# A change to a kernel

A Trainium2 kernel in raw Bass. Each change is traced through the code before it is run; then its result is given, and at the end why.

## The inputs

From the reference program:

~~~python
D_MODEL = 1024
BATCH = 1
SEQ = 256
DEPTH = 2
CHUNK = 64
Q_BLOCK = 128
EPS = 1e-6
SB_HEAD_DIM = 64
SB_WIDTH = D_MODEL // 2
SB_HEADS = SB_WIDTH // SB_HEAD_DIM
CONV_WIDTH = D_MODEL // 2
CONV_KERNEL = 31
EVEN_IN = 3 * SB_WIDTH + 2 * CONV_WIDTH
EVEN_MIX = SB_WIDTH + CONV_WIDTH
DIFF_HEAD_DIM = 64
DIFF_HEADS = D_MODEL // (2 * DIFF_HEAD_DIM)
DIFF_V_DIM = 2 * DIFF_HEAD_DIM
DIFF_QK_WIDTH = DIFF_HEADS * 2 * DIFF_HEAD_DIM
ODD_IN = 2 * DIFF_QK_WIDTH + DIFF_HEADS * DIFF_V_DIM
ODD_MIX = DIFF_HEADS * DIFF_V_DIM
ALIBI_MAX_EXP = 8.0
N_GROUPS = 4
EXPERTS_PER_GROUP = 8
N_EXPERTS = N_GROUPS * EXPERTS_PER_GROUP
TOP_K = 2
D_EXPERT = D_MODEL // 2
MOE_BLOCK = 256
N_EVEN = (DEPTH + 1) // 2
N_ODD = DEPTH // 2
kernel_name = "hybrid_stickbreak_conformer_diffattn_hmoe"
~~~

The reference program's inputs, by name, type and shape:

~~~text
x: float32 [1, 256, 1024]
c: float32 [1, 1024]
w_ada: float32 [2, 1024, 6144]
b_ada: float32 [2, 6144]
mix_norm_g: float32 [2, 1024]
ffn_norm_g: float32 [2, 1024]
even_w_in: float32 [1, 1024, 2560]
conv_b_glu: float32 [1, 1024]
conv_dw: float32 [1, 31, 512]
conv_dw_b: float32 [1, 512]
conv_ln_g: float32 [1, 512]
conv_ln_b: float32 [1, 512]
even_w_out: float32 [1, 1024, 1024]
odd_w_in: float32 [1, 1024, 3072]
qk_norm_q: float32 [1, 64]
qk_norm_k: float32 [1, 64]
lambda_q1: float32 [1, 64]
lambda_k1: float32 [1, 64]
lambda_q2: float32 [1, 64]
lambda_k2: float32 [1, 64]
diff_sub_g: float32 [1, 128]
odd_w_out: float32 [1, 1024, 1024]
moe_w_group: float32 [2, 1024, 4]
moe_b_group: float32 [2, 4]
moe_w_router: float32 [2, 1024, 32]
moe_b_router: float32 [2, 32]
moe_w_gate: float32 [2, 32, 1024, 512]
moe_w_up: float32 [2, 32, 1024, 512]
moe_w_down: float32 [2, 32, 512, 1024]
~~~

## The kernel

This version passes the check below. Parts that the changes do not touch are left out, as marked.

~~~python
import math
from contextlib import ExitStack
import concourse.bass as bass
from concourse import mybir
P = 128
F32 = mybir.dt.float32
BF16 = mybir.dt.bfloat16
I32 = mybir.dt.int32
U32 = mybir.dt.uint32
ALU = mybir.AluOpType
ACT = mybir.ActivationFunctionType
AX = mybir.AxisListType
# ... lines 13 to 17 left out
def build_trunk(nc, x, c, w_ada, b_ada, mix_norm_g, ffn_norm_g, even_w_in, conv_b_glu, conv_dw, conv_dw_b,
# ... lines 19 to 23 left out
    KD = D // P
# ... lines 25 to 27 left out
    HD = 64
# ... lines 29 to 36 left out
    EP = NE // WIDE
    SLOT2 = 64
    EP2 = NE // 2
    ROUNDS = -(-(S - SLOT) // SLOT2)
    LAM0 = 0.8 - 0.6 * math.exp(-0.3)
    QSCALE = HD ** -0.5
    NL = 8 + NE
    HALF = 512
    RING = 4
    ADA_FIRST = 6
    UNROLL = 2
    QUARTER = KD * F // 4
    ctx = ExitStack()
    with ctx:
        def sb(name, shape, dt=F32):
            return ctx.enter_context(nc.sbuf_tensor(name, shape, dt))
        def sem(name):
            return ctx.enter_context(nc.semaphore(name))
        RINGT = sb("weight_ring", [P, RING, 8 * 1024])
        X = sb("x_tokens", [P, TB, D])
# ... lines 57 to 62 stand in the diff
        BADA = sb("ada_bias", [P, 12, KD])
        CCOL = sb("cond_cols", [P, 3, KD])
        IDENT = sb("ident", [P, P])
        NEGS = sb("neg_tri_and_one", [P, 2, P])
        NEGTRI, NEGONE = NEGS[:, 0, :], NEGS[:, 1, :]
        ONES = sb("ones", [P, P])
        BEFORE = sb("before", [P, P], BF16)
        ALL = sb("all_ones", [P, P], BF16)
        HEADSUM = sb("head_sum", [P, P])
        SLOTNO = sb("slot_number", [P, P])
        EXPNO = sb("expert_number", [P, NE])
        GRPNO = sb("group_of_expert", [P, NE])
        NDIST = sb("neg_distance", [P, 3 * P])
        CV1 = sb("conv_taps", [P, TAPS * CB])
        CV2 = sb("small_cols", [P, 32])
        EPSC = CV2[:, 31:32]
        WR = sb("router_w", [P, 2, KD, NL])
        RB = sb("router_b", [P, 2, NL])
# ... lines 81 to 101 left out
        def part_of(at, *shape, dt=F32):
            n = math.prod(shape)
            words = n if dt == F32 else n // 2
            v = U[:, at:at + words]
# ... lines 106 to 149 left out
        TMPB = part_of(9472, TB, P)
        TMPC = part_of(9728, TB, P)
        PS = ctx.enter_context(nc.psum_tensor("psum", [P, 8, 512], F32))
        slab_in = [sem(f"slab_in_{i}") for i in range(RING)]
        rest_in = [sem(f"rest_in_{i}") for i in range(RING)]
        cond_in = sem("cond_in")
        x_in = sem("x_in")
        norm_in = [sem("norm_in_0"), sem("norm_in_1")]
        router_in = sem("router_in")
        router_packed = sem("router_packed")
        rows_in = sem("rows_in")
        vectors_in = sem("vectors_in")
        gate_bias_in = sem("gate_bias_in")
        pool_step = sem("pool_step")
        consts_ready = sem("consts_ready")
        dve_step = sem("dve_step")
        act_step = sem("act_step")
        cond_exp = sem("cond_exp")
# ... lines 168 to 173 stand in the diff
        rows_turned = sem("rows_turned")
        cols_ready = sem("cols_ready")
        norm_stat = sem("norm_stat")
        xn_ready = sem("xn_ready")
        xn_turned = sem("xn_turned")
        h_dve = sem("h_dve")
        h_act = sem("h_act")
        proj_done = sem("proj_done")
        qkv_out = sem("qkv_out")
        glu_out = sem("glu_out")
        glu_exp = sem("glu_exp")
        z_ready = sem("z_ready")
        softlog = sem("softlog")
        fail_sum_in = sem("fail_sum_in")
        fails_masked = sem("fails_masked")
        logs_ready = sem("logs_ready")
        logs_min = sem("logs_min")
        probs_exp = sem("probs_exp")
# ... lines 192 to 207 left out
        qk_rstd = sem("qk_rstd")
# ... lines 209 to 238 left out
        xt_dve = sem("xt_dve")
        xt_act = sem("xt_act")
        first_quarters = sem("first_quarters")
        last_quarters = sem("last_quarters")
        gate_done = sem("gate_done")
        up_done = sem("up_done")
        tanh_done = sem("tanh_done")
        t1_done = sem("t1_done")
        hidden_ready = sem("hidden_ready")
        hidden_turned = sem("hidden_turned")
        hiddenT_ready = sem("hiddenT_ready")
        weights_turned = sem("weights_turned")
        weightsT_ready = sem("weightsT_ready")
        down_done = sem("down_done")
        y_ready = sem("y_ready")
        combined = sem("combined")
        x_added = sem("x_added")
        slot_step = sem("slot_step")
        more = [{n: sem(f"more{L}_{n}") for n in ("slabs", "slots", "dve", "gathered", "gate", "tanh", "up", "turned",
# ... lines 258 to 274 stand in the diff
                      ada(7, 1), ada(4, 3), ("even_out", 0, 0, wout_done, 4), ada(5, 2)]
        mid_slabs = [("odd_in", 0, 1, proj_done, 26), ("odd_in", 1, 3, proj_done, 34), ("odd_in", 2, 0, proj_done, 38),
                     ada(8, 2), ada(9, 1), ada(10, 3), ("odd_out", 0, 0, wout_done, 8), ada(11, 2)]
        TURNS = [(1, 3, 0, 2), (1, 3, 0, 2)]
        MOE0 = [len(head_slabs), len(head_slabs) + 6 * EP + len(mid_slabs)]
        MID0 = MOE0[0] + 6 * EP
        assert (6 * UNROLL) % RING == 0 and EP % UNROLL == 0
        GROUP = 6 * UNROLL // RING
        ADDS = 4 * (EP + 1) + 1
        SPOT = ([slab[2] for slab in head_slabs] + list(TURNS[0]) * (6 * EP // RING)
                + [slab[2] for slab in mid_slabs] + list(TURNS[1]) * (6 * EP // RING))
        def place(n):
            return RINGT[:, SPOT[n], :]
        def landed(n):
            return 16 * SPOT[:n + 1].count(SPOT[n])
        def occupant(n):
            return max(m for m in range(n) if SPOT[m] == SPOT[n])
        def slab_index(kind, arg):
            for n, s in enumerate(head_slabs):
                if s[:2] == (kind, arg):
                    return n
            for n, s in enumerate(mid_slabs):
                if s[:2] == (kind, arg):
                    return MID0 + n
# ... lines 299 to 309 left out
        def wide(n, cols=1024):
            return place(n)[:, 0:KD * cols].rearrange("p (k n) -> p k n", k=KD)
        def pair_slab(n):
            return place(n).rearrange("p (e n) -> p e n", e=2)
        def quarter(n, half):
            return place(n)[:, half * WIDE * QUARTER:(half + 1) * WIDE * QUARTER].rearrange("p (e n) -> p e n", e=WIDE)
# ... lines 316 to 334 left out
        def _(sp):
            def load_fixed(n, kind, arg):
                if kind == "ada":
                    src = ada_src[arg // 6, :, :, (arg % 6) * D:(arg % 6 + 1) * D]
                    dst = wide(n)
                elif kind in ("even_in", "odd_in"):
# ... lines 341 to 343 left out
                    dst = wide(n, cols)
                else:
                    src, dst = out_srcs[kind], wide(n)
                first = ADA_FIRST if kind == "ada" else KD // 2
                sp.dma_start(dst[:, 0:first], src[:, 0:first]).then_inc(slab_in[SPOT[n]], 16)
                sp.dma_start(dst[:, first:KD], src[:, first:KD]).then_inc(rest_in[SPOT[n]], 16)
            LAST = 6 * EP - 2
            def load_unit(L, k, half, quad):
                n = MOE0[L] + k
                src = (gate_src, up_src, down_src)[k % 6 // 2]
                sp.dma_start(pair_slab(n)[:, half:half + 1, :],
                             src[L, :, bass.ds(quad * WIDE + (k % 2 * 2 + half), 1), :]).then_inc(
                    (slab_in, rest_in)[half][SPOT[n]], 16)
            def load_quarter(L, k, half):
                n = MOE0[L] + k
                at = (2 * (k % 2) + half) * QUARTER
                src, quad = (gate_src, 0) if k < 2 else (down_src, EP - 1)
                sp.dma_start(quarter(n, half), src[L, :, quad * WIDE:(quad + 1) * WIDE, at:at + QUARTER]).then_inc(
                    (slab_in, rest_in)[half][SPOT[n]], 16)
            def load_experts(L):
                for k in range(RING):
# ... lines 365 to 368 left out
                    for half in range(2):
                        if k < 2:
                            load_quarter(L, k, half)
                        else:
                            load_unit(L, k, half, 0)
                for k in range(2):
                    for half in range(2):
                        if k + half < 2:
                            sp.wait_ge(first_quarters, 3 * L + 2 * k + half + 1)
                        else:
                            sp.wait_ge(gate_done, EP * L + 1)
                        load_unit(L, k + RING, half, 0)
                def follow(turn, k):
                    sp.wait_ge(*slab_free(k % 6 // 2, turn * UNROLL + (EP * L + k // 6 + 1)))
                    for half in range(2):
                        load_unit(L, k + RING, half, turn * UNROLL + (k + RING) // 6)
# ... lines 385 to 391 left out
                for k in range(LAST - RING, LAST + 2 - RING):
                    sp.wait_ge(*slab_free(k % 6 // 2, EP * (L + 1)))
                    for half in range(2):
                        load_quarter(L, k + RING, half)
            sp.dma_start(CCOL[:, 0, :], c.rearrange("o (p k) -> p (o k)", k=KD)).then_inc(cond_in, 16)
# ... lines 397 to 423 left out
            for u in range(4):
                h, t = divmod(u, 2)
                sp.wait_ge(x_added, 2 * ADDS - 4 + u + 1)
                sp.dma_start(out[0, t * P:(t + 1) * P, h * HALF:(h + 1) * HALF],
                             X[:, t, h * HALF:(h + 1) * HALF]).then_inc(out_stored, 16)
            sp.wait_ge(out_stored, 16 * 4)
        @block.gpsimd
        def _(pool):
# ... lines 432 to 437 left out
            for t, v in ((IDENT, 0.0), (NEGTRI, -1.0), (NEGONE, -1.0), (ONES, 1.0), (ALL, 1.0), (BEFORE, 1.0),
# ... lines 439 to 461 left out
            def keep_past(tile, i, ready, done):
                pool.wait_ge(ready, i + 1)
                for h in range(2):
                    for at in (0, 2 * P):
                        v = tile[:, i % 2, h, at:at + P]
                        g.affine_select(out=v, in_=v, compare_op=ALU.is_gt, fill=0.0, base=0,
                                        pattern=[[1, P]], channel_multiplier=-1).then_inc(done, 1)
            for half in ((0, 1), (2, 3)):
                for i in half:
                    keep_past(SPe, i, fail_sum_in, fails_masked)
                for i in half:
# ... lines 473 to 482 left out
        def _(act):
# ... lines 484 to 505 left out
            a.activation(CCOL[:, 1, :], CCOL[:, 1, :], ACT.Exp, scale=-1.0).then_inc(cond_exp, 1)
# ... lines 507 to 513 left out
            def mixed_statistics(L, t):
                for h in range(2):
                    act.wait_ge(x_mixed, 4 * L + 2 * t + h + 1)
                    link(a.activation(XN[:, t, 4 * h:4 * h + 4, :].rearrange("p k q -> p (k q)"), X[:, t, h * HALF:(h + 1) * HALF],
# ... lines 518 to 526 left out
            def modulate(stage, t):
                act.wait_ge(ada_ready, 3 * stage + 2)
# ... lines 529 to 534 left out
            def copy_partials(n):
                act.wait_ge(ada_summed, sums_by(n))
                a.copy(PART[:, PART_SLOT[n], :], PS[:, ADA_BANK[n], 0:256]).then_inc(ada_copied, 1)
# ... lines 538 to 570 left out
            for u in range(8, 18):
                take_projection(u)
                if u in (10, 13):
                    copy_partials({10: 2, 13: 6}[u])
# ... lines 575 to 598 left out
            copy_partials(7)
# ... lines 600 to 610 left out
            def moe(L):
# ... lines 612 to 625 left out
                copy_partials(6 * L + 5)
# ... lines 627 to 671 left out
            for u in range(20):
# ... lines 673 to 678 left out
                if 1 <= u <= 16:
# ... lines 680 to 683 left out
                    link(a.activation(RSo[w % 2][:, :], PS[:, 4 + w % 2, 0:S], ACT.Ln, scale=1.0 / HD, bias=EPSC[:, 0:1]))
                    a.activation(RSo[w % 2][:, :], RSo[w % 2][:, :], ACT.Exp, scale=-0.5).then_inc(qk_rstd, 1)
                if u >= 18:
                    exps(u - 18)
                    act.wait_ge(proj_done, 18 + u + 1)
                if u >= 16:
                    v = u - 16
                    a.copy(Vo[:, v // 2, (v % 2) * HALF:(v % 2 + 1) * HALF], PS[:, 6 + u % 2, :]).then_inc(v_out, 1)
            def out_rstd(h):
                act.wait_ge(o_mean, h + 1)
                if h:
                    act.wait_ge(o_out, h)
                link(a.activation(RSo[0][:, :], PS[:, 7, 0:S], ACT.Ln, scale=1.0 / P, bias=EPSC[:, 0:1]))
                a.activation(RSo[0][:, :], RSo[0][:, :], ACT.Exp, scale=-0.5).then_inc(o_rstd, 1)
            for h in range(NH):
                act.wait_ge(diff_turned, h + 1)
                a.copy(PTo[:, :], PS[:, 2, 0:3 * P]).then_inc(diffT_ready, 1)
                if h:
# ... lines 702 to 709 stand in the diff
            moe(1)
        @block.vector
        def _(dve):
            v = nc.vector
            steps = [0]
            def link(ins):
                steps[0] += 1
                ins.then_inc(dve_step, 1)
                dve.wait_ge(dve_step, steps[0])
            dve.wait_ge(cond_in, 16)
            v.tensor_scalar(CCOL[:, 1, :], CCOL[:, 0, :], SIGMOID_FLOOR, None, ALU.max).then_inc(cond_negated, 1)
            dve.wait_ge(cond_exp, 1)
            link(v.tensor_scalar(CCOL[:, 1, :], CCOL[:, 1, :], 1.0, None, ALU.add))
            link(v.reciprocal(CCOL[:, 2, :], CCOL[:, 1, :]))
            link(v.tensor_tensor(CCOL[:, 1, :], CCOL[:, 0, :], CCOL[:, 2, :], ALU.mult))
            v.tensor_copy(CREP[:, :, :], CCOL[:, 1, :].unsqueeze(2).broadcast_to([P, KD, 32])).then_inc(cond_in_place, 1)
            def take_modulation(n):
                L, j = divmod(n, 6)
                st = 2 * L + j // 3
                if j % 3 < 2:
                    if n in COPIED:
                        dve.wait_ge(ada_copied, copies_by(n))
                        sums, picked = PART[:, PART_SLOT[n], :], PART[:, 0, :].rearrange("p (k q) -> p k q", k=KD)
                    else:
                        dve.wait_ge(ada_summed, sums_by(n))
                        sums, picked = PS[:, ADA_BANK[n], 0:256], PICK
                    link(v.tensor_tensor(picked.rearrange("p k q -> p q k"), sums.rearrange("p (q k) -> p q k", k=KD),
                                         OWN[:, :].unsqueeze(2).broadcast_to([P, 32, KD]), ALU.mult))
                    link(v.tensor_reduce((SHIFT, SCALE)[j % 3][:, st, :], picked, AX.X, ALU.add))
                if j in (0, 3):
                    v.tensor_tensor(SHIFT[:, st, :], SHIFT[:, st, :], BADA[:, n, :], ALU.add).then_inc(ada_ready, 1)
                elif j in (1, 4):
                    link(v.tensor_tensor(SCALE[:, st, :], SCALE[:, st, :], BADA[:, n, :], ALU.add))
                    v.scalar_tensor_tensor(out=SCALE[:, st, :], in0=SCALE[:, st, :], scalar=1.0, in1=GAIN[:, st, :],
                                           op0=ALU.add, op1=ALU.mult).then_inc(ada_ready, 1)
                else:
                    dve.wait_ge(ada_joined, n // 3 + 1)
                    row = GATE[:, j // 3, :]
                    if L == 0:
                        dve.wait_ge(vectors_in, 16 * N_VECTORS)
                    else:
                        dve.wait_ge(gate_bias_in, 32)
                    link(v.tensor_tensor(row[:, 0:HALF], PS[:, 6, :], row[:, 0:HALF], ALU.add))
                    v.tensor_tensor(row[:, HALF:D], PS[:, ADA_BANK[n], :], row[:, HALF:D], ALU.add).then_inc(ada_ready, 1)
# ... lines 754 to 757 left out
            def modulate(stage, t):
                dve.wait_ge(ada_ready, 3 * stage + 2)
# ... lines 760 to 765 left out
            def add_mixed(L, t):
                dve.wait_ge(ada_ready, 9 if L else 3)
                for h in range(2):
# ... lines 769 to 771 left out
                    link(v.tensor_tensor(y, y, GATE[:, 0, h * HALF:(h + 1) * HALF], ALU.mult))
                    xs = X[:, t, h * HALF:(h + 1) * HALF]
# ... lines 774 to 779 left out
            take_modulation(0)
# ... lines 781 to 783 left out
            take_modulation(1)
# ... lines 785 to 801 left out
            def conv_taps(lo, hi):
                for j in range(lo, hi):
# ... lines 804 to 831 left out
            take_modulation(2)
# ... lines 833 to 835 left out
            take_modulation(3)
# ... lines 837 to 841 left out
            take_modulation(4)
# ... lines 843 to 883 left out
            def moe(L):
                stage = 2 * L + 1
                for t in range(TB):
                    add_mixed(L, t)
                    if t == 0:
                        dve.wait_ge(router_packed, 2)
                        dve.wait_ge(ada_ready, 3 * stage + 2)
# ... lines 891 to 955 left out
                def add_combined(done):
                    for u in range(4):
                        h, t = divmod(u, 2)
                        dve.wait_ge(combined, done + u + 1)
                        xs = X[:, t, h * HALF:(h + 1) * HALF]
# ... lines 961 to 964 left out
                dve.wait_ge(ada_summed, sums_by((5, 11)[L]))
# ... lines 966 to 976 left out
                take_modulation(6 * L + 5)
                dve.wait_ge(ada_ready, 6 * (L + 1))
                if L == 0:
                    dve.wait_ge(norm_in[1], 16 * 3)
                    take_modulation(6)
                    take_modulation(7)
                with dve.Fori(0, EP // UNROLL) as i:
                    for j in range(UNROLL):
# ... lines 985 to 1009 left out
                        for h in range(2):
                            dve.wait_ge(down_done, n * 2 + (h + 1))
                            v.tensor_tensor(YS[:, h * HALF:(h + 1) * HALF], PS[:, 6 + h, :],
                                            GATE[:, 1, h * HALF:(h + 1) * HALF], ALU.mult).then_inc(y_ready, 1)
# ... lines 1014 to 1017 left out
                with dve.If(count > SLOT):
                    v.tensor_scalar(RANK[:, :, :], RANK[:, :, :], float(SLOT2 - SLOT), None, ALU.add).then_inc(m["dve"], 1)
                    with dve.Fori(0, ROUNDS) as r:
                        at = r * (per_round + per_pair * EP2) + 1
                        dve.wait_ge(m["dve"], at)
                        v.tensor_scalar(RANK[:, :, :], RANK[:, :, :], -float(SLOT2), None, ALU.add).then_inc(m["dve"], 1)
                        for n, f in enumerate(slot_positions()):
                            dve.wait_ge(m["dve"], at + n + 1)
                            f().then_inc(m["dve"], 1)
                        dve.wait_ge(m["dve"], at + 7)
                        v.tensor_copy(CNT[:, :], CNT[:, :]).then_inc(m["dve"], 1)
                        with dve.Fori(0, EP2) as q:
# ... lines 1030 to 1057 left out
                                                   in0=T1[:, :].rearrange("p (q k) -> p q k", k=KF), scalar=0.5,
                                                   in1=PS[:, 1, :].rearrange("p (q k) -> p q k", k=KF),
                                                   op0=ALU.mult, op1=ALU.mult).then_inc(m["dve"], 1)
                            dve.wait_ge(m["down"], step * 2 + 2)
                            for h in range(2):
                                v.tensor_tensor(YS[:, h * HALF:(h + 1) * HALF], PS[:, 6 + h, :],
                                                GATE[:, 1, h * HALF:(h + 1) * HALF], ALU.mult).then_inc(m["dve"], 1)
                            for u in range(4):
                                t, h = divmod(u, 2)
                                dve.wait_ge(m["combined"], step * 4 + (u + 1))
                                xs = X[:, t, h * HALF:(h + 1) * HALF]
                                v.tensor_tensor(xs, PS[:, u, :], xs, ALU.add).then_inc(m["added"], 1)
                    dve.wait_ge(m["added"], 4 * EP2 * ROUNDS)
            moe(0)
            v.tensor_copy(CREP1[:, :, :], CCOL[:, 1, :].unsqueeze(2).broadcast_to([P, KD, 32])).then_inc(cond_in_place, 1)
            for t in range(TB):
                normalise(2, t)
            for t in range(TB):
                modulate(2, t)
# ... lines 1077 to 1087 stand in the diff
                if h >= 2:
                    dve.wait_ge(diff_ready, 2 * (h - 1))
                for cc in range(2):
                    for t in range(TB):
                        at = slice(t * P, (1 + 2 * t) * P)
                        k = 2 * cc + t
                        ins = v.tensor_tensor_reduce(SCo[:, h % 2, cc, at], PS[:, cc, at], BIAS[:, h % 2, at],
                                                     1.0, LOWEST, ALU.add, ALU.max, STo[:, h % 2, k:k + 1])
                link(ins)
                v.tensor_scalar(STo[:, h % 2, 4:8], STo[:, h % 2, 0:4], -1.0, None, ALU.mult).then_inc(scores_max, 1)
            def head_out(h):
                dve.wait_ge(o_rstd, h + 1)
# ... lines 1100 to 1105 stand in the diff
                st = STo[:, h % 2, :]
                link(v.reciprocal(st[:, 12:16], st[:, 8:12]))
                v.tensor_scalar(st[:, 16:18], st[:, 14:16], LAM[:, 5:6], None, ALU.mult)
                if h >= 1:
                    dve.wait_ge(diff_turned, h)
                for t in range(TB):
                    at = slice(t * P, (1 + 2 * t) * P)
                    ins = v.tensor_scalar(SCo[:, h % 2, 0, at], SCo[:, h % 2, 0, at], st[:, 12 + t:13 + t], None, ALU.mult)
                link(ins)
                for t in range(TB):
                    at = slice(t * P, (1 + 2 * t) * P)
                    v.scalar_tensor_tensor(out=PRo[:, at], in0=SCo[:, h % 2, 1, at], scalar=st[:, 16 + t:17 + t],
                                           in1=SCo[:, h % 2, 0, at], op0=ALU.mult, op1=ALU.add).then_inc(diff_ready, 1)
                if h - 1 in fills1:
                    take_modulation(fills1[h - 1])
                if h + 2 < NH:
                    biased(h + 2)
                if h:
                    head_out(h - 1)
            head_out(NH - 1)
            moe(1)
        @block.tensor
        def _(pe):
            def mm(out_, lhsT, rhs, first, last, **kw):
                return pe.matmul(out_, lhsT, rhs, start=first, stop=last, **kw)
            def slab_ready(n):
                pe.wait_ge(slab_in[SPOT[n]], landed(n))
            def rest_ready(n):
                pe.wait_ge(rest_in[SPOT[n]], landed(n))
            def modulation_sums(n, lo=0, hi=KD):
# ... lines 1136 to 1147 stand in the diff
                        rest_ready(s)
                    for g in range(4):
# ... lines 1150 to 1155 stand in the diff
                if n == 2:
                    pe.wait_ge(cols_ready, 2)
                for g in range(4):
                    bank, at = (6, ADA_BANK[n])[g // 2], 256 * (g % 2)
                    ins = mm(PS[:, bank, at:at + 256], IDENT[:, 32 * g:32 * g + 1].broadcast_to([P, P]), PART[:, PART_SLOT[n], :],
                             True, True, skip_group_check=True)
                ins.then_inc(ada_joined, 1)
            def small_columns():
                pe.wait_ge(rows_in, 16 * N_ROWS)
                pe.transpose(PS[:, 6, 0:TAPS * CB], CROW[0:TAPS * CB, 0, :], IDENT[0:TAPS * CB, 0:TAPS * CB]).then_inc(rows_turned, 1)
                pe.transpose(PS[:, 6, P:P + 23], CROW[0:23, 1, :], IDENT[0:23, 0:23]).then_inc(rows_turned, 1)
            def turn_xn(stage, t):
                if stage % 2:
                    pe.wait_ge(x_mixed, 4 * (stage // 2) + 2 * t + 2)
                    src = X[:, t, :].rearrange("p (q k) -> p k q", k=KD)
                else:
                    pe.wait_ge(xn_ready, 2 * stage + t + 1)
                    src = XN[:, t]
# ... lines 1174 to 1180 left out
            def project_T(bank, w, cols, first_of=None, tiles=range(KD)):
                for k in tiles:
                    if first_of is not None and k == KD // 2:
                        rest_ready(first_of)
                    ins = mm(PS[:, bank, 0:S], w[:, k, cols:cols + P], HT[:, k, :], k == 0, k == KD - 1,
                             skip_group_check=True)
                return ins
            def project(bank, w, cols, t, first_of=None):
                for k in range(KD):
                    if first_of is not None and k == KD // 2:
                        rest_ready(first_of)
                    ins = mm(PS[:, bank, :], HT[:, k, t * P:(t + 1) * P], w[:, k, cols:cols + HALF], k == 0, k == KD - 1)
                return ins
            mixed = {}
            def mix_out(L, u, blocks):
                t, h = divmod(u, 2)
                slab = slab_index(("even_out", "odd_out")[L], 0)
                if (L, 0) not in mixed:
                    slab_ready(slab)
                    rest_ready(slab)
                    pe.wait_ge(ada_ready, (3, 11)[L])
                done = mixed.setdefault((L, u), set())
                for k in blocks:
                    ins = mm(PS[:, mixed_banks[u], :], HT[:, k, t * P:(t + 1) * P], wide(slab)[:, k, h * HALF:(h + 1) * HALF],
                             not done, len(done) == KD - 1, skip_group_check=True)
# ... lines 1206 to 1214 left out
            s = slab_index("even_in", 1)
            slab_ready(s)
            for half in range(2):
                if half == 1:
                    rest_ready(s)
                for u in range(CB):
                    for tokens in (slice(0, P), slice(P, S)) if u == 0 and half == 0 else (slice(0, S),):
                        if half == 0:
                            h_in_place(0, tokens.stop // P)
                        for k in range(half * KD // 2, (half + 1) * KD // 2):
                            ins = mm(PS[:, u, tokens], wide(s)[:, k, HALF + u * P:HALF + (u + 1) * P], HT[:, k, tokens],
                                     k == 0 and tokens.start == 0, k == KD - 1, skip_group_check=True)
                    if half == 1:
                        ins.then_inc(proj_done, 1)
            for u in range(CB, 18):
                s = slab_index("even_in", 1 if u in (8, 9) else 2 if u < 8 else 0)
# ... lines 1231 to 1238 left out
                if u < 8:
                    ins = project_T(u % 4, wide(s, CONV), (u - 4) * P, first_of)
                elif u < 10:
                    ins = project(u % 4, wide(s), 0, u - 8)
                else:
                    ins = project_T(u % 4, wide(s), (u - 10) * P, first_of)
# ... lines 1245 to 1247 left out
            def logits(i):
# ... lines 1249 to 1252 left out
                for h in range(2):
                    r = slice(h * HD, (h + 1) * HD)
                    b = 2 * (i % 2) + h
                    mm(PS[:, b, 0:S], KTe[r, i, 0:P], QTe[r, i, :], True, True)
                    ins = mm(PS[:, b, S:S + P], KTe[r, i, P:S], QTe[r, i, P:S], False, True, skip_group_check=True)
                ins.then_inc(z_ready, 1)
            def tails(i):
                pe.wait_ge(fails_masked, 4 * (i + 1))
                for h in range(2):
                    b = 2 * (i % 2) + h
                    s = SPe[:, i % 2, h, :]
                    mm(PS[:, b, 0:3 * P], NEGTRI[:, :], s, False, True, skip_group_check=True)
                    ins = mm(PS[:, b, P:S], NEGONE[:, :], s[:, S:S + P], False, True, skip_group_check=True)
                ins.then_inc(logs_ready, 1)
            def values(i):
# ... lines 1268 to 1270 left out
                for h in range(2):
# ... lines 1272 to 1274 left out
                    mm(o[:, 0:S], Ve[:, 0, cols], pr[:, 0:S], True, True, skip_group_check=True)
                    ins = mm(o[:, P:S], Ve[:, 1, cols], pr[:, S:S + P], False, True, skip_group_check=True)
# ... lines 1277 to 1279 left out
            gate_join(2)
            modulation_sums(3)
            def channel_sum(tile, at):
                for b in range(CB):
                    ins = mm(PS[:, 6, at:at + S], ONES[:, :], tile[:, b, :], b == 0, b == CB - 1, skip_group_check=True)
# ... lines 1285 to 1302 left out
            pe.wait_ge(ada_ready, 5)
# ... lines 1304 to 1317 left out
            def moe(L):
# ... lines 1319 to 1326 left out
                for t in range(TB):
                    if t:
                        pe.wait_ge(router_packed, 2)
                        for k in range(KD):
                            ins = mm(PS[:, 6, 0:NL], SHIFT[:, stage, k:k + 1].broadcast_to([P, P]), WR[:, L, k, :],
                                     k == 0, k == KD - 1, skip_group_check=True)
# ... lines 1333 to 1336 left out
                    for k in range(KD):
                        for e in range(2):
                            at = t * P + e * HD
                            ins = mm(PS[e * HD:(e + 1) * HD, 7, t * NL:(t + 1) * NL], HT[:, k, at:at + HD],
                                     WRS[:, k, :], k == 0, k == KD - 1, skip_group_check=True)
# ... lines 1342 to 1344 left out
                mm(PS[:, 7, P:P + NE], BEFORE[:, :], CHOSEN[:, 0, :], True, True, skip_group_check=True)
                mm(PS[:, 7, P + NE:P + 2 * NE], BEFORE[:, :], CHOSEN[:, 1, :], True, False, skip_group_check=True)
                mm(PS[:, 7, P + NE:P + 2 * NE], ALL[:, :], CHOSEN[:, 0, :], False, True,
                   skip_group_check=True).then_inc(rank_done, 1)
                mm(PS[:, 0, 0:NE], ALL[:, :], CHOSEN[:, 0, :], True, False, skip_group_check=True)
                mm(PS[:, 0, 0:NE], ALL[:, :], CHOSEN[:, 1, :], False, True,
                   skip_group_check=True).then_inc(counted, 1)
                def gather(buf, done):
                    for k in range(KD):
                        for t in range(TB):
                            ins = mm(PS[:, 2 + k // 4, (k % 4) * P:(k % 4 + 1) * P], XN[:, t, k, :], SG[:, buf, t, :],
# ... lines 1356 to 1358 left out
                def all_in(slabs):
                    for n, land in slabs:
                        pe.wait_ge(slab_in[SPOT[n]], land)
                        pe.wait_ge(rest_in[SPOT[n]], land)
                    pairs = [pair_slab(n) for n, _ in slabs]
                    return [pairs[e // 2][:, e % 2, :] for e in range(WIDE)]
                def widen(matrix, slabs, xt, done):
                    w = all_in(slabs)
                    for k in range(KD):
                        for e in range(WIDE):
                            ins = mm(PS[e * SLOT:(e + 1) * SLOT, matrix, :], xt[:, k, e * SLOT:(e + 1) * SLOT],
                                     w[e][:, k * F:(k + 1) * F], k == 0, k == KD - 1, skip_group_check=True)
                    ins.then_inc(done, 1)
                def narrow(slabs):
                    w = all_in(slabs)
                    for h in range(2):
                        for k in range(KF):
                            for e in range(WIDE):
                                ins = mm(PS[e * SLOT:(e + 1) * SLOT, 6 + h, :], HIDT[:, k, e * SLOT:(e + 1) * SLOT],
                                         w[e][:, k * D + h * HALF:k * D + (h + 1) * HALF], k == 0, k == KF - 1,
                                         skip_group_check=True)
                        ins.then_inc(down_done, 1)
                def quarters(slabs):
                    return [((slab_in, rest_in)[half][SPOT[n]], land, quarter(n, half)) for n, land in slabs for half in range(2)]
                def widen_first(slabs, xt, taken):
                    for part, (arrived, land, w) in enumerate(quarters(slabs)):
                        pe.wait_ge((xt_dve, xt_act)[part // 2], taken + 2 * (part % 2 + 1))
                        pe.wait_ge(arrived, land)
                        for k in (2 * part, 2 * part + 1):
                            for e in range(WIDE):
                                ins = mm(PS[e * SLOT:(e + 1) * SLOT, 0, :], xt[:, k, e * SLOT:(e + 1) * SLOT],
                                         w[:, e, k % 2 * F:(k % 2 + 1) * F], k == 0, k == KD - 1, skip_group_check=True)
                        ins.then_inc(first_quarters if part < 3 else gate_done, 1)
                def narrow_last(slabs):
                    for k, (arrived, land, w) in enumerate(quarters(slabs)):
                        pe.wait_ge(arrived, land)
                        for h in range(2):
                            for e in range(WIDE):
                                ins = mm(PS[e * SLOT:(e + 1) * SLOT, 6 + h, :], HIDT[:, k, e * SLOT:(e + 1) * SLOT],
                                         w[:, e, h * HALF:(h + 1) * HALF], k == 0, k == KF - 1, skip_group_check=True)
# ... lines 1399 to 1402 left out
                def widen_pair(bank, w, xt, done):
                    for k in range(KD):
                        for e in range(2):
                            ins = mm(PS[e * SLOT2:(e + 1) * SLOT2, bank, :], xt[:, k, e * SLOT2:(e + 1) * SLOT2],
                                     w[:, e, k * F:(k + 1) * F], k == 0, k == KD - 1, skip_group_check=True)
                    ins.then_inc(done, 1)
                def narrow_pair(w, h, done):
                    for k in range(KF):
                        for e in range(2):
                            ins = mm(PS[e * SLOT2:(e + 1) * SLOT2, 6 + h, :], HIDT[:, k, e * SLOT2:(e + 1) * SLOT2],
                                     w[:, e, k * D + h * HALF:k * D + (h + 1) * HALF], k == 0, k == KF - 1,
                                     skip_group_check=True)
# ... lines 1415 to 1423 left out
                def combine(buf, done, y):
                    for u in range(4):
# ... lines 1426 to 1430 left out
                        mm(PS[:, 4 + t, :], SWT[:, buf, t, :], YS[:, h * HALF:(h + 1) * HALF], True, True).then_inc(combined, 1)
                gate_join(6 * L + 5)
# ... lines 1433 to 1435 left out
                def quad(i, j, first=False, last=False):
                    n = i * UNROLL + (EP * L + j)
                    adds = i * (4 * UNROLL) + (ADDS * L + 1 + 4 * j)
                    def slabs(matrix):
                        both = [MOE0[L] + 6 * j + 2 * matrix + half for half in range(2)]
                        return [(s, i * (16 * GROUP) + landed(s)) for s in both]
# ... lines 1442 to 1450 left out
                    pe.wait_ge(ada_ready, 6 * (L + 1))
# ... lines 1452 to 1480 left out
                with pe.If(count > SLOT):
                    pe.wait_ge(x_added, ADDS * (L + 1))
                    with pe.Fori(0, ROUNDS) as r:
                        with pe.Fori(0, EP2) as q:
# ... lines 1485 to 1499 left out
                            for u in range(4):
                                t, h = divmod(u, 2)
                                mm(PS[:, u, :], SWT[:, 0, t, :], YS[:, h * HALF:(h + 1) * HALF],
# ... lines 1503 to 1508 left out
            def head_sums(u):
                pe.wait_ge(qk_squared, u + 1)
                if u >= 2:
                    pe.wait_ge(qk_rstd, u - 1)
                mm(PS[:, 4 + u % 2, 0:S], HEADSUM[:, :], SQo[u % 2][:, :], True, True).then_inc(qk_mean, 1)
            def scores(h):
                if h == 0:
                    pe.wait_ge(qk_out, 16)
                if h:
                    pe.wait_ge(scores_max, h)
                for t in range(TB):
                    for cc in range(2):
                        r = slice(cc * HD, (cc + 1) * HD)
                        ins = mm(PS[:, cc, t * P:(1 + 2 * t) * P], QTo[r, h, t * P:(t + 1) * P],
                                 KTo[r, h, 0:(t + 1) * P], True, True, skip_group_check=True)
                ins.then_inc(scores_done, 1)
            for u in range(20):
                s = slab_index("odd_in", 0 if u < 8 else 1 if u < 16 else 2)
                if u in (0, 8, 16):
                    slab_ready(s)
                if 4 <= u < 16:
                    pe.wait_ge(qk_out, u - 3)
# ... lines 1531 to 1536 stand in the diff
                    rest_ready(s)
                if u < 4:
                    ins = project_T(u, wide(s), u * P, None, range(KD // 2, KD))
                elif u < 16:
                    ins = project_T(u % 4, wide(s), (u % 8) * P, first_of)
                else:
                    ins = project(6 + u % 2, wide(s), ((u - 16) % 2) * HALF, (u - 16) // 2, first_of)
                ins.then_inc(proj_done, 1)
                if 1 <= u <= 16:
                    head_sums(u - 1)
                if u in (17, 18):
                    scores(u - 17)
            def head_mean(h):
                pe.wait_ge(o_squared, h + 1)
                mm(PS[:, 7, 0:S], ONES[:, :], SQo[0][:, :], True, True, skip_group_check=True).then_inc(o_mean, 1)
            early = {3: range(0, 1), 4: range(1, 3), 5: range(3, 4), 6: range(4, 5), 7: range(5, 6)}
            for h in range(NH):
                pe.wait_ge(diff_ready, 2 * (h + 1))
                if h:
                    pe.wait_ge(diffT_ready, h)
                for n in range(3):
                    ins = pe.transpose(PS[:, 2, n * P:(n + 1) * P], PRo[:, n * P:(n + 1) * P], IDENT[:, :])
                ins.then_inc(diff_turned, 1)
                if h:
                    head_mean(h - 1)
                if h + 2 < NH:
                    scores(h + 2)
                if h in fills1:
                    modulation_sums(fills1[h])
                if h in early:
                    pe.wait_ge(o_out, early[h].stop)
                    for u in range(2):
                        mix_out(1, u, early[h])
                pe.wait_ge(diffT_ready, h + 1)
                if h:
                    pe.wait_ge(o_out, h)
                else:
                    pe.wait_ge(v_out, 4)
# ... lines 1575 to 1582 stand in the diff
            head_mean(NH - 1)
            mix_out(1, 2, range(4))
            pe.wait_ge(o_out, NH)
            for u in range(2):
                mix_out(1, u, (NH - 1,))
            moe(1)
N_ROWS = 6 + 4
N_VECTORS = 2 + 4 + 4
_INS = ["x", "c", "w_ada", "b_ada", "mix_norm_g", "ffn_norm_g", "even_w_in", "conv_b_glu", "conv_dw", "conv_dw_b",
        "conv_ln_g", "conv_ln_b", "even_w_out", "odd_w_in", "qk_norm_q", "qk_norm_k", "lambda_q1", "lambda_k1",
        "lambda_q2", "lambda_k2", "diff_sub_g", "odd_w_out", "moe_w_group", "moe_b_group", "moe_w_router",
        "moe_b_router", "moe_w_gate", "moe_w_up", "moe_w_down"]
def kernel(**inputs):
    import numpy as np
    import concourse.bacc as bacc
    from concourse.bass_utils import run_bass_kernel_spmd
    nc = bacc.Bacc("TRN2", target_bir_lowering=False, num_devices=1)
    arrays, args = {}, []
    for name in _INS:
# ... lines 1602 to 1608 left out
~~~

## The check

Each version is built for the chip and then run in the instruction-level simulator with its race detector on. The run must end, and the outputs must be finite and agree with the reference within bounds. A version can fail by a data race, a semaphore race, a deadlock, NaN or inf, wrong values, a read of memory that it has not written, or a refusal by the build. The simulator fills memory that was never written with NaN and refuses most reads of bytes that still belong to an earlier tile.

## Change 1, to the kernel above

~~~diff
--- before.py
+++ after.py
@@ -57,6 +57,7 @@
         HT = sb("h_or_mix_T", [P, KD, S])
         GATE = sb("gate_rows", [P, 2, D])
         PART = sb("ada_partials", [P, 4, 256])
+        ROWS = PART[:, :, :].rearrange("p g n -> p (g n)")
         SHIFT = sb("shift", [P, 4, KD])
         SCALE = sb("scale", [P, 4, KD])
         GAIN = sb("norm_gain", [P, 4, KD])
@@ -168,6 +169,8 @@
         cond_in_place = sem("cond_in_place")
         cond_negated = sem("cond_negated")
         ada_summed = sem("ada_summed")
+        ada_weighted = sem("ada_weighted")
+        weight_step = sem("weight_step")
         ada_copied = sem("ada_copied")
         ada_joined = sem("ada_joined")
         ada_ready = sem("ada_ready")
@@ -258,17 +261,20 @@
                                                    "copied", "down", "combined", "added")} for L in range(2)]
         out_stored = sem("out_stored")
         fills = {0: 3, 1: 4}
-        fills1 = {0: 8, 1: 9, 2: 10}
-        ADA_ORDER = (0, 1, 2, 6, 3, 7, 4, 5, 8, 9, 10, 11)
-        ADA_BANK = (4, 5, 4, 5, 5, 4, 5, 4, 4, 5, 4, 5)
-        COPIED = (2, 6, 7, 5, 8, 11)
-        PART_SLOT = {2: 0, 6: 2, 7: 3, 5: 1, 8: 0, 11: 1}
+        fills1 = {0: 10}
+        ADA_ORDER = (0, 1, 2, 6, 3, 7, 4, 5, 9, 10, 11)
+        WEIGHTED = (8, 9)
+        ADA_BANK = (4, 5, 4, 5, 5, 4, 5, 4, 7, 4, 5, 5)
+        COPIED = (2, 6, 7, 5, 11)
+        PART_SLOT = {2: 0, 6: 2, 7: 3, 5: 1, 11: 1}
         ADA_HEAD = ADA_ORDER[:8]
         def sums_by(n):
             return ADA_ORDER.index(n) + 1
         def copies_by(n):
             return COPIED.index(n) + 1
         def ada(n, at):
+            if n in WEIGHTED:
+                return ("ada", n, at, ada_weighted, WEIGHTED.index(n) + 1)
             return ("ada", n, at, ada_summed, sums_by(n))
         head_slabs = [ada(0, 0), ada(1, 1), ("even_in", 1, 2, proj_done, 10), ("even_in", 2, 3, proj_done, 8),
                       ("even_in", 0, 0, proj_done, 18), ada(2, 1), ada(6, 3), ada(3, 2),
@@ -702,8 +708,6 @@
                     out_rstd(h - 1)
                 if h + 2 < NH:
                     exps(h + 2)
-                if h == 0:
-                    copy_partials(fills1[h])
                 act.wait_ge(o_done, h + 1)
                 a.activation(SQo[0][:, :], PS[:, 3, 0:S], ACT.Square).then_inc(o_squared, 1)
             out_rstd(NH - 1)
@@ -1077,11 +1081,37 @@
             dve.wait_ge(lam_exp, 1)
             link(v.tensor_tensor(LAM[:, 4:5], LAM[:, 3:4], LAM[:, 2:3], ALU.subtract))
             link(v.tensor_scalar(LAM[:, 5:6], LAM[:, 4:5], -LAM0, None, ALU.add))
+            weighted = [0]
+            def weigh(n, lo, hi):
+                s = slab_index("ada", n)
+                for k in range(lo, hi):
+                    if k == 0:
+                        dve.wait_ge(slab_in[SPOT[s]], landed(s))
+                        if n == 9:
+                            dve.wait_ge(ada_joined, 3)
+                        ins = v.tensor_scalar(ROWS, wide(s)[:, k, :], CCOL[:, 1, k:k + 1], None, ALU.mult)
+                    else:
+                        if k == ADA_FIRST:
+                            dve.wait_ge(rest_in[SPOT[s]], landed(s))
+                        dve.wait_ge(weight_step, weighted[0])
+                        ins = v.scalar_tensor_tensor(out=ROWS, in0=wide(s)[:, k, :], scalar=CCOL[:, 1, k:k + 1], in1=ROWS,
+                                                     op0=ALU.mult, op1=ALU.add)
+                    if k < KD - 1:
+                        weighted[0] += 1
+                        ins.then_inc(weight_step, 1)
+                    else:
+                        ins.then_inc(ada_weighted, 1)
             for u in range(16):
                 dve.wait_ge(qk_rstd, u + 1)
                 dst, gain = (QTo, CV2[:, 24:25]) if u < 8 else (KTo, CV2[:, 22:23])
                 v.scalar_tensor_tensor(out=dst[:, u % 8, :], in0=PS[:, u % 4, 0:S], scalar=gain, in1=RSo[u % 2][:, :],
                                        op0=ALU.mult, op1=ALU.mult).then_inc(qk_out, 1)
+                if 3 <= u < 11:
+                    weigh(8, u - 3, u - 2)
+                if u == 14:
+                    take_modulation(8)
+                if 11 <= u < 15:
+                    weigh(9, 2 * (u - 11), 2 * (u - 10))
             def biased(h):
                 dve.wait_ge(scores_done, h + 1)
                 dve.wait_ge(head_bias, h + 1)
@@ -1100,6 +1130,7 @@
                 v.scalar_tensor_tensor(out=HT[:, h, :], in0=PS[:, 3, 0:S], scalar=CV2[:, 23:24], in1=RSo[0][:, :],
                                        op0=ALU.mult, op1=ALU.mult).then_inc(o_out, 1)
             biased(0)
+            take_modulation(9)
             biased(1)
             for h in range(NH):
                 dve.wait_ge(scores_exp, 4 * (h + 1))
@@ -1136,12 +1167,12 @@
                 s = slab_index("ada", n)
                 if lo == 0:
                     slab_ready(s)
-                    if n in (0, 8):
-                        pe.wait_ge(cond_in_place, 1 + n // 8)
+                    if n in (0, 10):
+                        pe.wait_ge(cond_in_place, 1 + n // 10)
                     if n in (3, 5):
                         pe.wait_ge(ada_copied, copies_by({3: 6, 5: 7}[n]))
                     elif n > 1:
-                        pe.wait_ge(ada_ready, {2: 1, 6: 2, 7: 3, 4: 4, 8: 8, 9: 8, 10: 9, 11: 10}[n])
+                        pe.wait_ge(ada_ready, {2: 1, 6: 2, 7: 3, 4: 4, 10: 9, 11: 11}[n])
                 cond = CREP if n in ADA_HEAD else CREP1
                 for k in range(lo, hi):
                     if k == ADA_FIRST:
@@ -1150,6 +1181,18 @@
                         ins = mm(PS[32 * g:32 * g + 32, ADA_BANK[n], 0:256], cond[:, k, :], wide(s)[:, k, 256 * g:256 * g + 256],
                                  k == 0, k == KD - 1, skip_group_check=True)
                 if hi == KD:
+                    ins.then_inc(ada_summed, 1)
+            def add_rows(n):
+                pe.wait_ge(ada_weighted, WEIGHTED.index(n) + 1)
+                if n == 8:
+                    for half in range(2):
+                        ins = mm(PS[:, 6 + half, :], ONES[:, :], ROWS[:, half * HALF:(half + 1) * HALF], True, True)
+                    ins.then_inc(ada_joined, 1)
+                else:
+                    pe.wait_ge(qk_rstd, 16)
+                    for g in range(4):
+                        ins = mm(PS[32 * g:32 * g + 32, ADA_BANK[n], 0:256], ONES[:, 0:32], ROWS[:, 256 * g:256 * g + 256],
+                                 True, True, skip_group_check=True)
                     ins.then_inc(ada_summed, 1)
             def gate_join(n):
                 pe.wait_ge(ada_copied, copies_by(n))
@@ -1531,6 +1574,12 @@
                 if u >= 18:
                     pe.wait_ge(v_out, u - 17)
                 first_of = s if u in (8, 16) else None
+                if u == 12:
+                    add_rows(8)
+                if u == 16:
+                    pe.wait_ge(ada_ready, 9)
+                if u == 18:
+                    add_rows(9)
                 if u == 0:
                     for w in range(4):
                         project_T(w, wide(s), w * P, None, range(KD // 2))
@@ -1575,8 +1624,6 @@
                 mm(PS[:, 3, 0:S], Vo[:, 0, h * P:(h + 1) * P], PTo[:, 0:S], True, True, skip_group_check=True)
                 mm(PS[:, 3, P:S], Vo[:, 1, h * P:(h + 1) * P], PTo[:, S:S + P], False, True,
                    skip_group_check=True).then_inc(o_done, 1)
-                if h == 0:
-                    gate_join(fills1[h])
             pe.wait_ge(o_out, NH - 1)
             for u in range(2):
                 mix_out(1, u, (NH - 2,))
~~~

### Trace

1. Hunks in diff order.
   - `ROWS` is a flat [P, 1024] F32 view of `PART`.
   - Semaphores `ada_weighted` and `weight_step` are added.
   - `fills1` becomes {0: 10}. `ADA_ORDER` loses 8, `WEIGHTED` is (8, 9), `ADA_BANK` puts 8 in bank 7, 9 in bank 4 and 10 in bank 5. `COPIED` and `PART_SLOT` lose 8. `ada()` releases slabs 8 and 9 by `ada_weighted`.
   - ACT loses `copy_partials(8)`.
   - DVE gains `weigh`, called in the 16-trip loop, plus `take_modulation(8)` at u=14 and `take_modulation(9)` after `biased(0)`.
   - PE wait constants in `modulation_sums` change. `add_rows` is new, called at u=12 and u=18, with a wait at u=16. `gate_join(8)` is removed.

2. Arithmetic of `weigh` and `add_rows(8)`. `CCOL[:, 1, :]` holds c times its sigmoid, the source of `CREP` and `CREP1`. After k=0..7, ROWS[p, n] = sum over k of w[p,k,n]·cond[p,k]. `ONES` as lhsT sums over partitions and puts the result on all 128 rows: columns 0..511 in bank 6 and 512..1023 in bank 7. `take_modulation(8)` adds `PS[:, 6, :]` and `PS[:, ADA_BANK[8], :]`, with ADA_BANK[8] = 7. Each output is 512 fp32, one full bank. The values agree.

3. `add_rows(9)`. For g=0..3 it writes rows 32g..32g+31 of bank 4, columns 0..255, with the sums of columns 256g..256g+255. `take_modulation(9)` picks q with `OWN` from the same grouped layout that `modulation_sums` makes. The four starts are in four quadrants; the Trainium skill's PSUM page says clearing goes by bank × quadrant, so none harms another. 9 is not in `COPIED`, so the sums come from PSUM bank 4. Correct layout.

4. Operands. `scalar_tensor_tensor` reads the ring slab, `ROWS` and a [P,1] `CCOL` pointer, all F32 in SBUF from partition 0. `tensor_scalar` has one tensor input. `ONES[:, 0:32]` gives 32 output rows at starts 0/32/64/96. All legal.

5. Does each multiply-add see the previous `ROWS`? For n=8, k=0..6 increment `weight_step` to 7; k=1 waits 1, k=7 waits 7 and increments `ada_weighted` to 1. For n=9, k=0 makes 8, k=1 waits 8, k=7 waits 14 and makes `ada_weighted` 2. Every read-after-write has a wait, as the vector page requires on one engine.

6. Who else uses the `PART` bytes? Slot 1 is read by `gate_join(5)`; DVE's `take_modulation(5)` waited `ada_joined` 2 in `moe(0)`. Slots 2 and 3 and scratch slot 0 are used by DVE's own linked `take_modulation(6)` and (7). ACT's copies for them were awaited. `weigh(9)` overwrites `ROWS` only after `ada_joined` 3, incremented by the last `add_rows(8)` matmul. Later `copy_partials(11)` writes slot 1 after `ada_summed` 11, which PE raises after the `add_rows(9)` matmuls, and matmuls complete in order. No unordered overlap.

7. Slab arrival and release. DVE waits `slab_in` at k=0 and `rest_in` at k=6, matching `ADA_FIRST` = 6. Trips: u=3 does k=0, u=9 does k=6, u=10 does k=7. For 9: u=11 k=0,1; u=12 k=2,3; u=13 k=4,5; u=14 k=6,7. Slab 11 replaces 8 in spot 2 after `ada_weighted` 1. Spot 1's next load after slab 9 is released by the tuple's `ada_weighted` 2. The chain makes the last increment cover the earlier reads.

8. Is there a cycle at u=11/12? DVE at u=11 waits `qk_rstd` 12, then `ada_joined` 3. PE at u=12 waits `qk_out` 9 and `ada_weighted` 1. The latter comes from DVE u=10, needing `qk_rstd` 11, thus `head_sums(10)` at PE u=11. Hence PE reaches `add_rows(8)` without DVE u=11. Slab 9 needs `proj_done` 26, PE u=7. This closes.

9. Cycle at u=16? PE waits `ada_ready` 9. DVE's `take_modulation(8)` at u=14 needs `qk_rstd` 15, from `head_sums(14)` at PE u=15, and `ada_joined` 3. It also needs `gate_bias_in` 32. The place of that load is in left-out lines. If it is in the SP queue, behind `ada(10)` it would need `proj_done` 34, already reached at PE u=15; there only behind `odd_out` (38) would it block. The printed lines do not show such a placement, so this remains a risk, not a finding.

10. At u=18 PE waits `v_out` 1, then `ada_weighted` 2 (DVE u=14) and `qk_rstd` 16 (`head_sums(15)` at PE u=16). DVE then passes `biased(0)` on `scores_done` 1 from PE u=17, and `take_modulation(9)` on `ada_summed` 9. `scores(1)` needs `scores_max` 1, already given. Progress holds.

11. Banks. Banks 6 and 7 at u=12: DVE's `moe(0)` reads precede `ada_weighted` 1. V projections into bank 6 (u=16) and 7 (u=17) come after `ada_ready` 9, so after both gate reads; the second row's increment follows a linked first read. Bank 4 at u=18: ACT's reads are over by `qk_rstd` 16. Bank 5 for `modulation_sums(10)` at h=0 was last read for `head_sums(15)`, covered by the same wait. DVE reads bank 4 while PE may write bank 5: different banks. `modulation_sums(11)` in bank 5 waits `ada_ready` 11, after 10 is read.

12. Counts. `ada_ready`: 8 gives 9, 9 gives 10, 10 gives 11, so `mix_out(1)`'s 11 and `add_mixed(1)`'s 9 hold. `ada_summed`: 9→9, 10→10, 11→11, matching `sums_by`. `copies_by(11)` = 5 after 2, 6, 7, 5. `cond_in_place` for 10 is 2. `ada_joined`: 2, 5, 8, 11 give 1..4, and `take_modulation(8)` waits 3. Removed copy and join for 8 go together. All consistent.

13. `PICK`, whose definition is left out, is now written earlier, after `biased(0)`. DVE's `qk_out` work and `head_sums` are complete by then; the printed lines show no live bytes under it.

14. Weighing: steps 2 to 8 and 10 to 12 close. The riskiest new access is `weigh(9)` overwriting `ROWS` while PE may read it, closed by `dve.wait_ge(ada_joined, 3)`. The residual doubts are the hidden gate-bias load order and `PICK`'s location. The forecast is a pass.

Verdict before the run: it passes the check (chance of passing: 83 in 100).

### Result

The version passed the check. It also gave the right result on a Trainium2 chip.

## Why change 1 passed

A near version deadlocked:

~~~text
DeadlockException: Deadlock detected!
simulate(): machine quiescent with 38 timeline(s) still parked — deadlock:
  Core 0: DVE waits for ACT, ACT waits for PE, PE waits for DVE.
  The program has branches, so an instruction said to be still to come may never run.
  Core 0: DVE is stuck at I-2276 (TensorScalarPtr, kernel.py:1107): qk_rstd (Sem164) is 15 and must be >= 16. ACT I-1156 (Activation, kernel.py:691) would add 1, but comes 
~~~

From that version to this one:

~~~diff
--- before.py
+++ after.py
@@ -1109,5 +1109,5 @@
                 if 3 <= u < 11:
                     weigh(8, u - 3, u - 2)
-                if u == 15:
+                if u == 14:
                     take_modulation(8)
                 if 11 <= u < 15:
~~~

The tightest place is the handshake at PE trip u=16. Before its projection, and so before `head_sums(15)`, PE executes `pe.wait_ge(ada_ready, 9)`. That ninth increment comes from `take_modulation(8)` on DVE. `if u == 14:` puts it after `dve.wait_ge(qk_rstd, u + 1)` with value 15. `qk_rstd` 15 follows from `head_sums(14)`, which PE issues at u=15. The gate also needs `ada_joined` 3, from `add_rows(8)` at u=12. Both come before PE's wait, so it can be met.

In the near version the call stood under `if u == 15:`, after the wait for `qk_rstd` 16. That sixteenth value needs `head_sums(15)`, behind PE's wait for `ada_ready` 9. The message reports exactly this: DVE is stuck with `qk_rstd` 15, needing 16, in the ring DVE waits for ACT, ACT for PE, PE for DVE. The text is cut before it names the PE instruction; it is likely the `ada_ready` wait, by the code. The deciding rule comes from the code: each engine's stream puts these waits in program order, and a wait must not stand ahead of work that its own increment needs.

The trace in hindsight. Step 9 decided it: it traced `ada_ready` 9 back to `qk_rstd` 15 and `head_sums(14)` at PE u=15. One step has a false phrase. Step 10: "`scores(1)` needs `scores_max` 1, already given"; nothing printed makes it already given there. `biased(0)` still supplies it, after `scores_done` 1 from PE u=17, and no later PE work is needed for that, so progress holds. Step 9's gate-bias load order and step 13's place for `PICK` rested on left-out lines. The pass shows that the load order does not block, and that `PICK` caused no fault in this run. Step 14 named the `ROWS` overwrite as riskiest, while the near version broke at step 9's handshake.

To carry over. When one engine's work is moved into another's pipelined loop and the other engine waits for it, write down which trip's semaphore value gates the moved call, and check that the waiting engine issues the producer of that value before its own wait.
